# A change to a kernel

A Trainium2 kernel in raw Bass for eight cores. Each change is traced through the code before it is run; then its result is given, and at the end why.

## The inputs

From the reference program:

~~~python
D_MODEL = 1024
BATCH = 8
SEQ = 2048
DEPTH = 2
HEAD_DIM = 64
CONV_CH = D_MODEL // 4
LRU_WIDTH = D_MODEL // 4
LRU_HEADS = LRU_WIDTH // HEAD_DIM
ATT_WIDTH = D_MODEL // 2
ATT_HEADS = ATT_WIDTH // HEAD_DIM
D_MIX = CONV_CH + LRU_WIDTH + ATT_WIDTH
D_IN_PROJ = 2 * CONV_CH + 2 * LRU_WIDTH + 3 * ATT_WIDTH
IN_SPLITS = (CONV_CH, 2 * CONV_CH, 2 * CONV_CH + LRU_WIDTH, 2 * CONV_CH + 2 * LRU_WIDTH,
             2 * CONV_CH + 2 * LRU_WIDTH + ATT_WIDTH, 2 * CONV_CH + 2 * LRU_WIDTH + 2 * ATT_WIDTH)
CONV_KERNEL = 31
LRU_CONV_KERNEL = 4
LRU_C = 8.0
DILATED_PATTERNS = ((128, 1), (512, 4), (2048, 16))
ROPE_THETA = 10000.0
N_MEM = 256
MEM_HEADS = 4
MEM_HEAD_DIM = D_MODEL // MEM_HEADS
D_FF = 2816
FFN_CONV_KERNEL = 3
EPS = 1e-6
def setup_inputs(seed: int = 0) -> dict:
    key = jax.random.key(seed)
    ks = iter(jax.random.split(key, 40))
    L = DEPTH
    f32 = jnp.float32
    def nrm(shape, fan_in):
        return jax.random.normal(next(ks), shape, f32) * (fan_in ** -0.5)
    def gain(shape):
        return 1.0 + 0.05 * jax.random.normal(next(ks), shape, f32)
    def bias(shape):
        return 0.02 * jax.random.normal(next(ks), shape, f32)
    x = jax.random.normal(next(ks), (BATCH, SEQ, D_MODEL), f32)
    mem = jax.random.normal(next(ks), (BATCH, N_MEM, D_MODEL), f32)
    u = jax.random.uniform(next(ks), (L, LRU_WIDTH), f32, 0.9, 0.999)
    a0 = u ** (1.0 / LRU_C)
    lru_lambda = jnp.log(a0) - jnp.log1p(-a0)
    blk = LRU_WIDTH // LRU_HEADS
    return {
        "x": x,
        "mem": mem,
        "g_mix_pre": gain((L, D_MODEL)),
        "w_in": nrm((L, D_MODEL, D_IN_PROJ), D_MODEL),
        "conv_w": nrm((L, CONV_KERNEL, CONV_CH), CONV_KERNEL),
        "conv_b": bias((L, CONV_CH)),
        "conv_ln_g": gain((L, CONV_CH)),
        "conv_ln_b": bias((L, CONV_CH)),
        "lru_conv_w": nrm((L, LRU_CONV_KERNEL, LRU_WIDTH), LRU_CONV_KERNEL),
        "lru_conv_b": bias((L, LRU_WIDTH)),
        "lru_w_a": nrm((L, LRU_HEADS, blk, blk), blk),
        "lru_b_a": bias((L, LRU_WIDTH)),
        "lru_w_i": nrm((L, LRU_HEADS, blk, blk), blk),
        "lru_b_i": bias((L, LRU_WIDTH)),
        "lru_lambda": lru_lambda,
        "w_out": nrm((L, D_MIX, D_MODEL), D_MIX),
        "g_mix_post": gain((L, D_MODEL)),
        "g_mem_pre": gain((L, D_MODEL)),
        "g_mem_kv": gain((L, D_MODEL)),
        "w_mem_q": nrm((L, D_MODEL, D_MODEL), D_MODEL),
        "w_mem_kv": nrm((L, D_MODEL, 2 * D_MODEL), D_MODEL),
        "w_mem_o": nrm((L, D_MODEL, D_MODEL), D_MODEL),
        "g_mem_post": gain((L, D_MODEL)),
        "g_ffn_pre": gain((L, D_MODEL)),
        "w_up": nrm((L, D_MODEL, 2 * D_FF), D_MODEL),
        "ffn_conv_w": nrm((L, FFN_CONV_KERNEL, 2 * D_FF), FFN_CONV_KERNEL),
        "ffn_conv_b": bias((L, 2 * D_FF)),
        "w_down": nrm((L, D_FF, D_MODEL), D_FF),
        "g_ffn_post": gain((L, D_MODEL)),
    }
~~~

## The kernel

This version passes the check below. Parts that the changes do not touch are left out, as marked.

~~~python
import contextlib
import numpy as np
import concourse.bass as bass
import concourse.mybir as mybir
from concourse.bass_utils import run_bass_kernel_spmd
F32 = mybir.dt.float32
BF16 = mybir.dt.bfloat16
AF = mybir.ActivationFunctionType
ALU = mybir.AluOpType
S = 2048
D = 1024
NL = 2
TB = 512
NTB = 4
NMEM = 256
DFF = 2816
NGC = 22
HT = 1024
# ... lines 19 to 23 left out
for _n, _w in [("g_mix_pre", 8), ("g_mix_post", 8), ("g_mem_pre", 8), ("g_mem_kv", 8), ("g_mem_post", 8),
               ("g_ffn_pre", 8), ("g_ffn_post", 8), ("conv_w", 64), ("conv_b", 2), ("conv_ln_g", 2),
               ("conv_ln_b", 2), ("lru_conv_w", 8), ("lru_conv_b", 2), ("lru_b_a", 2), ("lru_b_i", 2),
               ("lru_lambda", 2), ("ffn_conv_w", 132), ("ffn_conv_b", 44)]:
    PC[_n] = _o
    _o += _w
NPAR = -(-_o // 8) * 8
W_IN_EXT = 2560
SEMAPHORES = ["setup_sp", "setup_pool", "masks", "xin0", "xin1", "xin2", "xin3", "xin4", "sqv", "xst0", "xst1", "xre0", "xre1", "consts", "full", "sq", "rs", "h", "x",
# ... lines 33 to 39 stand in the diff
    return slice(h * HT, (h + 1) * HT)
class Book:
    def __init__(self, handles, past):
        self.handles, self.past = handles, past
        self.count = {s: 0 for s in handles}
        self.spot = {}
        self.seen = {}
        self.bank_of, self.in_bank, self.next_bank, self.held = {}, {}, 0, {}
        self.rings, self.slot_of = {}, {}
    def hit(self, sem, *events, by=1):
        self.count[sem] += by
        for e in events:
            self.spot[e] = (sem, self.count[sem])
        return self.handles[sem], by
    def due(self, engine, *events):
        args = []
        for e in events:
            if self.past is None:
                continue
            sem, value = self.past.spot[e]
            if self.seen.get((engine, sem), 0) < value:
                self.seen[(engine, sem)] = value
                args.append((self.handles[sem], value))
        return args
    def open_tile(self, tile, banks=1, hold=False, at=None):
        b = self.next_bank if at is None else at
        while at is None and b % banks or any(b + i in self.held for i in range(banks)):
            b = (b + 1) % 8
        self.next_bank = (b + banks) % 8
        emptied = []
        for i in range(b, b + banks):
            if i in self.in_bank and ("emptied", self.in_bank[i]) not in emptied:
                emptied.append(("emptied", self.in_bank[i]))
            self.in_bank[i] = tile
            if hold:
                self.held[i] = tile
        self.bank_of[tile] = b
        return b, emptied
    def close_tile(self, tile):
        self.held = {b: t for b, t in self.held.items() if t != tile}
    def bank(self, tile):
        return self.bank_of[tile] if self.past is None else self.past.bank_of[tile]
    def take(self, ring, n, key):
        held = self.rings.setdefault(ring, [])
        i = len(held)
        held.append(key)
        self.slot_of[(ring, key)] = i % n
        return i % n, [held[i - n]] if i >= n else []
    def slot(self, ring, key):
        return (self if self.past is None else self.past).slot_of.get((ring, key), 0)
class Weave:
    def __init__(self):
        self.sides = []
    def add(self, side, delay=0, every=1):
        one = [side, delay, every]
        self.sides.append(one)
        return one
# ... lines 97 to 99 left out
    def tick(self):
        for one in list(self.sides):
            if one[1] > 0:
                one[1] -= 1
            else:
                one[1] = one[2] - 1
                self.step(one)
    def finish(self, *some):
        for one in (some or list(self.sides)):
            while one in self.sides:
                self.step(one)
class Weights:
# ... lines 112 to 120 left out
        self.index = {w: n for n, w in enumerate(self.order)}
        self.asked = 0
    def slot(self, w):
        return self.index[w] % 4
def program(nc, bk, wts, dr, sb, psum):
    ps = [psum[:, b * TB:(b + 1) * TB] for b in range(8)]
    XH, HH, PAR, MSK, MEAN, IDENT, CST = (sb[n] for n in ("XH", "HH", "PAR", "MSK", "MEAN", "IDENT", "CST"))
    SQY, SQX, RS, WS = (sb[n] for n in ("SQY", "SQX", "RS", "WS"))
    WV, VS, GW, CSN, RT, QT, KT, VR, PP, P2, OS, R2, CA = (
        sb[n] for n in ("WV", "VS", "GW", "CSN", "RT", "QT", "KT", "VR", "PP", "P2", "OS", "R2", "CA"))
    UPB, STG, X4, TAPS, EYE, SGT, AC, BG, BX = (sb[n] for n in ("UPB", "STG", "X4", "TAPS", "EYE", "SGT", "AC", "BG", "BX"))
# ... lines 132 to 138 stand in the diff
        c = PC[name] + i
        return PAR[:, l, c:c + 1]
    def pair(b):
        return psum[:, b * TB:b * TB + HT]
    def yf(h, c):
        return YFH[h][:, c, :] if c < 4 else YFX[h][:, c - 4, :]
    def mixed(kc):
        return CA[:, kc, :] if kc < 2 else (BG[:, kc - 2, :] if kc < 4 else QT[:, kc - 4, :])
# ... lines 147 to 154 left out
    def pe_stat_y(pe, nm):
        tile = ("norm", nm)
        b, emptied = bk.open_tile(tile, 2, hold=True)
        for c in range(8):
            for w in bk.due("pe", ("consts",), ("sq", nm, c), *(emptied if c == 0 else [])):
                pe.wait_ge(*w)
            for tq in range(2):
                mm = pe.matmul(ps[b + tq], MEAN, SQY[:, bk.slot("sqy", (nm, c)), tbs(tq)], start=c == 0, stop=c == 7)
            mm.then_inc(*bk.hit("full", ("sq_used", nm, c), *([("full", tile)] if c == 7 else [])))
            yield
        bk.close_tile(tile)
    def pe_stat_x(pe, nm):
        tile = ("norm", nm)
        b, emptied = bk.open_tile(tile, 2, hold=True)
        for c in range(8):
            for tq in range(2):
                for w in bk.due("pe", ("consts",), ("sq", nm, c, tq), *(emptied if c == 0 else [])):
                    pe.wait_ge(*w)
                pe.matmul(ps[b + tq], MEAN, SQX[:, bk.slot("sqx", (nm, c, tq)), :], start=c == 0, stop=c == 7).then_inc(
                    *bk.hit("full", ("sq_used", nm, c, tq), *([("full", tile)] if c == 7 and tq == 1 else [])))
            yield
        bk.close_tile(tile)
    def act_root(act, nm, width=HT):
        tile = ("norm", nm)
        b = bk.bank(tile)
        slot, prev = bk.take("rs", 2, nm)
        for w in bk.due("act", ("consts",), ("full", tile), *[("rs_used", key) for key in prev]):
            act.wait_ge(*w)
        act.activation(out=RS[:, slot, 0:width], in_=psum[:, b * TB:b * TB + width], func=AF.Ln, bias=EPSAP, scale=1.0).then_inc(
            *bk.hit("rs", ("rs_ln", nm), ("emptied", tile)))
        for w in bk.due("act", ("rs_ln", nm)):
            act.wait_ge(*w)
        act.activation(out=RS[:, slot, 0:width], in_=RS[:, slot, 0:width], func=AF.Exp, scale=-0.5).then_inc(
            *bk.hit("rs", ("rs", nm)))
# ... lines 189 to 191 left out
    def act_pre(act, nm):
        l, kind, h = nm
        for c in range(8):
            for tq in range(2):
                slot, prev = bk.take("sqx", 4, (nm, c, tq))
# ... lines 197 to 200 left out
                act.activation(out=SQX[:, slot, :], in_=XH[h][:, c, tbs(tq)], func=AF.Square).then_inc(
# ... lines 202 to 206 left out
    def dve_first(dve):
        for c in range(8):
# ... lines 209 to 211 left out
            dve.tensor_tensor(out=SQX[:, bk.slot("sqx", (FIRST, c, 1)), :], in0=x, in1=x, op=ALU.mult).then_inc(
# ... lines 213 to 221 left out
    def dve_pre(dve, nm):
        l, kind, h = nm
        for c in range(8):
            for w in bk.due("dve", ("rs", nm), x_made(nm, c), *h_free(nm)):
                dve.wait_ge(*w)
            dve.scalar_tensor_tensor(out=HH[h][:, c, :], in0=XH[h][:, c, :], scalar=par(l, "g_" + kind, c),
                                     in1=RS[:, bk.slot("rs", nm), :], op0=ALU.mult, op1=ALU.mult).then_inc(
                *bk.hit("h", ("h", l, kind, c, h), *([("rs_used", nm)] if c == 7 else [])))
            yield
    def dve_post(dve, nm, src):
        l, kind, h = nm
        def scale(c):
            for w in bk.due("dve", ("rs", nm), ("y", l, kind, h, c)):
                dve.wait_ge(*w)
            dve.scalar_tensor_tensor(out=src(h, c), in0=src(h, c), scalar=par(l, "g_" + kind, c), in1=RS[:, bk.slot("rs", nm), :],
                                     op0=ALU.mult, op1=ALU.mult).then_inc(
                *bk.hit("ynorm", ("ynorm", nm, c), *([("rs_used", nm)] if c == 7 else [])))
        scale(0)
        for c in range(8):
            if c < 7:
                scale(c + 1)
            for w in bk.due("dve", ("ynorm", nm, c), *([("x_back", l, h)] if kind == "mix_post" else [])):
                dve.wait_ge(*w)
            dve.tensor_tensor(out=XH[h][:, c, :], in0=XH[h][:, c, :], in1=src(h, c), op=ALU.add).then_inc(
                *bk.hit("x", ("x", nm, c), ("y_used", l, kind, h, c)))
            yield
    def run(side):
        for _ in side:
            pass
# ... lines 251 to 253 left out
    def by(side, n):
# ... lines 255 to 257 left out
    def pe_proj(pe, tile, w, rhs, events, used=False):
        b, emptied = bk.open_tile(tile)
        s = wts.slot(w)
        for kc in range(8):
            for x in bk.due("pe", *((("w", w), *emptied) if kc == 0 else ()), *events(kc)):
                pe.wait_ge(*x)
            mm = pe.matmul(ps[b], WS[:, s, kc, :], rhs(kc), start=kc == 0, stop=kc == 7)
        mm.then_inc(*bk.hit("full", ("full", tile), *([("w_used", w)] if used else [])))
    def pe_half(pe, tile, w, rhs, events):
        b, emptied = bk.open_tile(tile, 2)
        s = wts.slot(w)
        for tq in range(2):
            for kc in range(8):
                for x in bk.due("pe", *((("w", w), *emptied) if kc + tq == 0 else ()), *events(kc)):
                    pe.wait_ge(*x)
                mm = pe.matmul(ps[b + tq], WS[:, s, kc, :], rhs(kc, tq), start=kc == 0, stop=kc == 7)
        mm.then_inc(*bk.hit("full", ("full", tile), ("w_used", w)))
# ... lines 275 to 281 left out
    def pool_feed(pool, last):
        while wts.asked <= min(last, len(wts.order) - 1):
# ... lines 284 to 287 left out
            pool.dma_start(out=WS[:, n % 4, :, :], in_=w_source(w)).then_inc(*bk.hit("ws%d" % (n % 4), ("w", w), by=16))
# ... lines 289 to 294 left out
        for oc in range(8):
            pe_half(pe, ("y", l, kind, h, oc), (wname, l, h, oc), lambda kc, tq: src(kc)[:, tbs(2 * h + tq)], lambda kc: mixed_made(l, h, kc))
            weave.tick()
    def act_y(act, l, kind, h, oc, dst, before):
        tile = ("y", l, kind, h, oc)
        nm = (l, kind, h)
        slot, prev = bk.take("sqy", 2, (nm, oc))
        for w in bk.due("act", ("full", tile), *[("sq_used", *key) for key in prev]):
            act.wait_ge(*w)
        act.activation(out=SQY[:, slot, :], in_=pair(bk.bank(tile)), func=AF.Square).then_inc(*bk.hit("sq", ("sq", nm, oc)))
        for w in bk.due("act", *before):
            act.wait_ge(*w)
        act.copy(out=dst(h, oc), in_=pair(bk.bank(tile))).then_inc(*bk.hit("y", tile, ("emptied", tile)))
    def act_proj_out(act, weave, l, kind, h, free):
        for oc in range(8):
# ... lines 310 to 317 left out
        for i, (g, tq) in enumerate(GROUPS):
# ... lines 319 to 342 left out
    def pe_v(pe, l, blk):
        tile = ("v", l, blk)
        h, i = blk // 8, blk % 8
        b, emptied = bk.open_tile(tile)
        for kc in range(8):
            for w in bk.due("pe", *((("wv", l), *emptied) if kc == 0 else ()), ("h", l, "mix_pre", kc, h)):
                pe.wait_ge(*w)
            mm = pe.matmul(ps[b], HH[h][:, kc, 128 * i:128 * i + 128], WV[:, kc, :], start=kc == 0, stop=kc == 7)
        mm.then_inc(*bk.hit("full", ("full", tile)))
    def act_project(act, weave, l, h):
# ... lines 353 to 381 left out
        for ch in range(2):
            for tq in range(2):
                tb = 2 * h + tq
                tile = ("a_gate", l, ch, tb)
                before = [("glu", l, *glu_at(4 * h + 2 * ch + tq - 2))] if 4 * h + 2 * ch + tq >= 2 else []
# ... lines 387 to 393 left out
        for tq in range(2):
# ... lines 395 to 400 left out
        for tq in range(2):
# ... lines 402 to 419 left out
        for i, (g, tq) in enumerate(GROUPS):
# ... lines 421 to 482 left out
        n, slot = rotation(h, g, tq, qk)
# ... lines 484 to 520 left out
        for tq in range(2):
# ... lines 522 to 539 left out
        for i, (g, tq) in enumerate(GROUPS):
# ... lines 541 to 555 left out
        sp.dma_start(out=dr["xd"][h, c], in_=XH[h][:, c, :]).then_inc(*bk.hit("xst%d" % h, ("x_stored", l, h), by=16))
# ... lines 557 to 559 left out
    LAST = {20 * p + 7 + 4 * m: (p, m) for p in range(4) for m in range(4)}
# ... lines 561 to 596 left out
        b, emptied = bk.open_tile(tile, 2, at=2 * (t % 2))
# ... lines 598 to 607 left out
        mm.then_inc(*bk.hit("full", ("full", tile)))
# ... lines 609 to 646 left out
        mm.then_inc(*bk.hit("full", ("pv_done", l, u), *([("full", tile), ("full", sums)] if t in LAST else []),
                            *([("v_used", l, p, pat)] if m == 3 and i == 1 else [])))
# ... lines 649 to 677 left out
            mm.then_inc(*bk.hit("full", ("full", tile)))
    def pe_ln(pe, l, tb, kind):
        tile = (kind, l, tb)
        b, emptied = bk.open_tile(tile, at=7)
# ... lines 682 to 685 left out
        mm.then_inc(*bk.hit("full", ("full", tile)))
# ... lines 687 to 697 left out
            mm.then_inc(*bk.hit("full", ("full", tile), *([("lru_full", l, it)] if a else [])))
    def pe_gate(pe, l, it, n):
        ch, hf = it_at(it)
        a, tq = n // 2, n % 2
        tile = ("lru", l, it, n)
        b, emptied = bk.open_tile(tile, at=6)
# ... lines 704 to 706 left out
            *bk.hit("full", ("full", tile), *([("lru_full", l, it)] if n == 3 else [])))
# ... lines 708 to 769 left out
        tile = ("norm", l, tb)
# ... lines 771 to 773 left out
            *bk.hit("rs", ("ln_ln", l, tb), ("emptied", tile)))
# ... lines 775 to 815 left out
        a, tq = n // 2, n % 2
# ... lines 817 to 847 left out
        before = [("lru_full", l, it - 1)] if it % 2 else [("full", ("norm", (l - 1, "ffn_post", 1)))] if it == 0 and l else []
# ... lines 849 to 907 left out
        for at, name in ((8, "lru_b_a"), (10, "lru_b_i"), (12, "conv_ln_g"), (14, "conv_ln_b")):
# ... lines 909 to 944 left out
    def dve_tap(dve, l, it, j):
# ... lines 946 to 948 left out
        if j == 0:
# ... lines 950 to 953 left out
            else:
                before = [("y_used", l - 1, "ffn_post", 1, 7)] if l else []
# ... lines 956 to 997 left out
        for h, c, before in ([(0, c, [("u", l, 3, 3), *[("x4", l, n) for n in (5, 6, 7)]]) for c in range(6)] + [(0, 6, [("cat", l, 1, 2)])] + [(1, c, [("lru_out", l, 3)]) for c in range(4)]
                             + [(0, 7, [("full", ("conv", l, 1, 3))])] + [(1, c, [("full", ("conv", l, 1, 3))]) for c in range(4, 8)]):
# ... lines 1000 to 1003 left out
    def sp_taps(sp, l, n):
        tb, ch = n // 2, n % 2
        before = [("full", ("conv", l, ch_, tb_)) for tb_, ch_ in [((n - 3) // 2, (n - 3) % 2)] if n >= 3]
        for w in bk.due("sp", ("upad", l), *[("glu", l, ch, i) for i in range(tb + 1)], ("h", l, "mix_pre", 7, 1), *stored(l, 1), *before):
            sp.wait_ge(*w)
        for c in range(4):
            for i in range(4):
                at = 2 + i + TB * tb
# ... lines 1012 to 1014 left out
    def sp_values(sp, l, n):
        p, pat = n // 3, (2, 0, 1)[n % 3]
        slot, prev = bk.take("vr", 5, (p, pat)) if l == 0 else (bk.slot("vr", (p, pat)), [((n - 5) // 3, (2, 0, 1)[(n - 5) % 3])] if n >= 5 else [])
        before = [("v_used", l, *key) for key in prev]
# ... lines 1019 to 1032 left out
        sp.dma_start(out=dst.rearrange("p (m r) c -> p m r c", m=4) if pat == 1 else dst, in_=src).then_inc(
            *bk.hit("vr%d" % slot, ("v_in", l, p, pat), by=16))
    def pe_kv_stat(pe, l):
        nm = (l, "kv", 0)
        b, emptied = bk.open_tile(("norm", nm), hold=True)
        for c in range(8):
            for w in bk.due("pe", ("sq", nm, c), *(emptied if c == 0 else [])):
                pe.wait_ge(*w)
            mm = pe.matmul(ps[b][:, 0:NMEM], MEAN, SQX[:, bk.slot("sqx", (nm, c)), 0:NMEM], start=c == 0, stop=c == 7)
# ... lines 1042 to 1044 left out
                    bk.close_tile(("norm", nm))
# ... lines 1046 to 1052 left out
    def pe_kv(pe, l, name, i):
        tile = (name, l, i)
        b, emptied = bk.open_tile(tile)
        for o in range(2):
            oc = 2 * i + o
            for kc in range(8):
                for w in bk.due("pe", *emptied, ("wk", l, name, oc // 2), ("memn", l, kc)):
                    pe.wait_ge(*w)
                mm = pe.matmul(ps[b][:, NMEM * o:NMEM * o + NMEM], WK[:, oc, kc, :], MN[:, kc, :], start=kc == 0, stop=kc == 7)
        mm.then_inc(*bk.hit("full", ("full", tile)))
    def pe_a(pe, l, hd, d):
        tile = ("am", l, hd, d)
        b, emptied = bk.open_tile(tile, 2)
        for dd in range(4):
            for j in (2 * hd, 2 * hd + 1):
                for w in bk.due("pe", *emptied, ("w", ("mq", l, j)), ("km", l, hd)):
                    pe.wait_ge(*w)
                mm = pe.matmul(ps[b + dd // 2][:, NMEM * (dd % 2):NMEM * (dd % 2) + NMEM], w_tile(("mq", l, j))[:, 4 * d + dd, :], KM[:, j, :],
                               start=j % 2 == 0, stop=j % 2 == 1)
        mm.then_inc(*bk.hit("full", ("full", tile), *([("w_used", ("mq", l, j)) for j in (2 * hd, 2 * hd + 1)] if d else [])))
    def pe_b(pe, l, hd, kt):
        tile = ("bm", l, 2 * hd + kt)
        b, emptied = bk.open_tile(tile, 2)
        for n in range(2):
            for j in (2 * hd, 2 * hd + 1):
                for w in bk.due("pe", *emptied, ("w", ("mo", l, j)), ("vm", l, hd)):
                    pe.wait_ge(*w)
                mm = pe.matmul(ps[b + n], VM[:, j, 128 * kt:128 * kt + 128], w_tile(("mo", l, j))[:, 4 * n:4 * n + 4, :].rearrange("p a c -> p (a c)"),
                               start=j % 2 == 0, stop=j % 2 == 1)
        mm.then_inc(*bk.hit("full", ("full", tile), *([("w_used", ("mo", l, j)) for j in (2 * hd, 2 * hd + 1)] if kt else [])))
    def pe_scores_mem(pe, weave, l, h, hd):
        for kt in range(2):
            tile = ("cs", l, h, hd, kt)
            b, emptied = bk.open_tile(tile, 2)
            at = NMEM * hd + 128 * kt
            for tq in range(2):
                for dc in range(8):
                    for w in bk.due("pe", *emptied, ("am", l, hd, dc // 4), ("h", l, "mem_pre", dc, h)):
                        pe.wait_ge(*w)
                    mm = pe.matmul(ps[b + tq], AM[:, dc, at:at + 128], HH[h][:, dc, tbs(tq)], start=dc == 0, stop=dc == 7)
            mm.then_inc(*bk.hit("full", ("full", tile)))
            weave.tick()
    def pe_den_mem(pe, l, h, hd):
        tile = ("cd", l, h, hd)
        b, emptied = bk.open_tile(tile, 2)
        for kt in range(2):
            for tq in range(2):
                for w in bk.due("pe", *emptied, ("pm", l, h, hd, kt)):
                    pe.wait_ge(*w)
                mm = pe.matmul(ps[b + tq], MEAN, PM[:, 2 * hd + kt, tbs(tq)], start=kt == 0, stop=kt == 1)
        mm.then_inc(*bk.hit("full", ("full", tile)))
# ... lines 1104 to 1108 left out
    def pe_y_part(pe, l, h, oc, kcs, b, emptied):
        for tq in range(2):
            for kc in kcs:
                for w in bk.due("pe", *emptied, ("bm", l, kc), ("pn", l, h, kc // 2, kc % 2)):
                    pe.wait_ge(*w)
                mm = pe.matmul(ps[b + tq], BM[:, kc, 128 * oc:128 * oc + 128], PM[:, kc, tbs(tq)], start=kc == 0, stop=kc == 7)
        if kcs[-1] == 7:
            mm.then_inc(*bk.hit("full", ("full", ("y", l, "mem_post", h, oc))))
    def pe_y(pe, weave, l, h):
# ... lines 1118 to 1122 left out
        at = {}
        for oc in range(2):
# ... lines 1125 to 1129 left out
        at[2] = bk.open_tile(("y", l, "mem_post", h, 2), 2, at=bk.bank(("cd", l, h, 3)))
# ... lines 1131 to 1137 left out
        for oc in range(3, 8):
            pe_y_part(pe, l, h, oc, range(8), *bk.open_tile(("y", l, "mem_post", h, oc), 2))
            weave.tick()
    def act_kv_norm(act, l):
        nm = (l, "kv", 0)
        for c in range(8):
            slot, prev = bk.take("sqx", 4, (nm, c))
            for w in bk.due("act", ("memx", l), *[("sq_used", *key) for key in prev]):
                act.wait_ge(*w)
            act.activation(out=SQX[:, slot, 0:NMEM], in_=MT[:, c, :], func=AF.Square).then_inc(*bk.hit("sq", ("sq", nm, c)))
# ... lines 1148 to 1153 left out
    def act_kv(act, l, name, i):
# ... lines 1155 to 1157 left out
        act.copy(out=(KM if name == "km" else VM)[:, 2 * i:2 * i + 2, :].rearrange("p a t -> p (a t)"), in_=ps[bk.bank(tile)]).then_inc(
            *bk.hit(name, (name, l, i), ("emptied", tile)))
    def act_a(act, l, hd, d):
        tile = ("am", l, hd, d)
        for w in bk.due("act", ("full", tile)):
            act.wait_ge(*w)
        act.copy(out=AM[:, 4 * d:4 * d + 4, NMEM * hd:NMEM * hd + NMEM], in_=pair(bk.bank(tile)).rearrange("p (a t) -> p a t", a=4)).then_inc(
            *bk.hit("am", ("am", l, hd, d), ("emptied", tile)))
    def act_b_mem(act, l, kc):
        tile = ("bm", l, kc)
        for w in bk.due("act", ("full", tile)):
            act.wait_ge(*w)
        act.copy(out=BM[:, kc, :], in_=pair(bk.bank(tile))).then_inc(*bk.hit("bm", ("bm", l, kc), ("emptied", tile)))
    def act_s(act, weave, l, h):
        for hd in range(4):
            for kt in range(2):
# ... lines 1174 to 1176 left out
                act.activation(out=PM[:, 2 * hd + kt, :], in_=pair(bk.bank(tile)), func=AF.Exp, scale=1.0 / 16.0).then_inc(
# ... lines 1178 to 1181 left out
    def act_den_mem(act, l, h, hd):
# ... lines 1183 to 1186 left out
        act.activation(out=DN[:, n % 2, :], in_=pair(bk.bank(tile)), func=AF.Ln, scale=float(D)).then_inc(
            *bk.hit("den", ("den_ln", l, h, hd), ("emptied", tile)))
        for w in bk.due("act", ("den_ln", l, h, hd)):
            act.wait_ge(*w)
        act.activation(out=DN[:, n % 2, :], in_=DN[:, n % 2, :], func=AF.Exp, scale=-1.0).then_inc(*bk.hit("den", ("den", l, h, hd)))
    def dve_kv_norm(dve, l):
        nm = (l, "kv", 0)
        for c in range(8):
            for w in bk.due("dve", ("rs", nm), ("memx", l)):
                dve.wait_ge(*w)
            dve.scalar_tensor_tensor(out=MN[:, c, :], in0=MT[:, c, :], scalar=par(l, "g_mem_kv", c), in1=RS[:, bk.slot("rs", nm), 0:NMEM],
                                     op0=ALU.mult, op1=ALU.mult).then_inc(*bk.hit("memn", ("memn", l, c), *([("rs_used", nm)] if c == 7 else [])))
    def dve_share(dve, l, h, hd):
        for kt in range(2):
# ... lines 1201 to 1203 left out
            dve.tensor_tensor(out=p, in0=p, in1=DN[:, hd % 2, :], op=ALU.mult).then_inc(*bk.hit("pn", ("pn", l, h, hd, kt)))
    def pool_wk(pool, l, name, i, *before):
        for w in bk.due("pool", *before):
            pool.wait_ge(*w)
        oc = 2 * i + 8 * (name == "vm")
        pool.dma_start(out=WK[:, 2 * i:2 * i + 2, :, :], in_=dr["w_mkv"][l, oc:oc + 2].rearrange("a p k c -> p a k c")).then_inc(
            *bk.hit("wk%d" % i, ("wk", l, name, i), by=16))
    def pool_cross(pool, l):
# ... lines 1212 to 1215 left out
        for i in range(2):
            for w in bk.due("pool", ("full", ("y", l, "mix_post", 1, 7))):
                pool.wait_ge(*w)
            pool.dma_start(out=WQ[:, 2 * i:2 * i + 2, :, :], in_=dr["w_mq"][l, 4 + 2 * i:6 + 2 * i].rearrange("a p k c -> p a k c")).then_inc(
# ... lines 1220 to 1224 left out
        for i in range(2):
            for w in bk.due("pool", ("y_used", l, "mix_post", 1, 4 + i)):
                pool.wait_ge(*w)
            pool.dma_start(out=WO[:, 2 * i:2 * i + 2, :, :], in_=dr["w_mo"][l, 4 + 2 * i:6 + 2 * i].rearrange("a p k c -> p a k c")).then_inc(
# ... lines 1229 to 1231 left out
    DOWN = [(0, 0), (1, 0), (0, 1), (1, 1)] + [(oc, part) for oc in range(2, 8) for part in range(2)]
    HG = NGC // 2
# ... lines 1234 to 1236 left out
        for gc, which in UP:
# ... lines 1238 to 1240 left out
    def pe_down(pe, weave, l, h):
        at = {}
        for n, (oc, part) in enumerate(DOWN):
            tile = ("y", l, "ffn_post", h, oc)
            b, emptied = at.get(oc) or bk.open_tile(tile, 2)
            at[oc] = (b, [])
            n += len(DOWN) * h
            for tq in range(2):
                for i in range(HG):
                    gc = HG * part + i
                    for w in bk.due("pe", ("wd", l, n), *emptied, ("g", l, h, gc)):
                        pe.wait_ge(*w)
                    mm = pe.matmul(ps[b + tq], WD[:, n % 3, i, :], G[:, gc, tbs(tq)], start=gc == 0, stop=gc == NGC - 1)
# ... lines 1254 to 1259 stand in the diff
            tile = ("up", l, h, gc, which)
            b = bk.bank(tile)
            free = [("g", l, h, gc - 2)] if gc >= 2 else ([("g", l, 0, NGC - 2 + gc)] if h else [])
            for w in bk.due("act", ("full", tile), *free):
                act.wait_ge(*w)
            if h == 0:
                act.copy(out=FIX[:, cc, 0:2], in_=psum[:, b * TB + HT - 2:b * TB + HT]).then_inc(*bk.hit("halo", ("halo", l, cc)))
            out = conv_buf(gc, which)
            if h:
                for w in bk.due("act", ("fix", l)):
                    act.wait_ge(*w)
                for t in range(2):
                    act.activation(out=out[:, t:t + 1], in_=psum[:, b * TB + t:b * TB + t + 1], func=AF.Identity, bias=FIX[:, cc, t:t + 1],
                                   scale=par(l, "ffn_conv_w", 3 * cc + 2))
            act.activation(out=out[:, 2 * h:HT], in_=psum[:, b * TB + 2 * h:b * TB + HT], func=AF.Identity, bias=par(l, "ffn_conv_b", cc),
                           scale=par(l, "ffn_conv_w", 3 * cc + 2)).then_inc(*bk.hit("ug", ("ug", tile)))
# ... lines 1276 to 1279 left out
    def act_gelu(act, l, h, gc):
        for w in bk.due("act", ("conv", ("up", l, h, gc, 0))):
            act.wait_ge(*w)
        act.activation(out=conv_buf(gc, 0), in_=conv_buf(gc, 0), func=AF.Gelu_apprx_tanh).then_inc(*bk.hit("gelu", ("gelu", l, h, gc)))
    def act_down(act, weave, l, h):
        for oc in range(8):
            act_y(act, l, "ffn_post", h, oc, yf, yf_free(l, h, oc))
            weave.tick()
# ... lines 1288 to 1291 left out
    def dve_up(dve, weave, l, h):
        for gc, which in UP:
# ... lines 1294 to 1299 left out
            dve.scalar_tensor_tensor(out=out[:, 1:HT], in0=psum[:, b * TB:b * TB + HT - 1], scalar=par(l, "ffn_conv_w", 3 * cc + 1),
                                     in1=out[:, 1:HT], op0=ALU.mult, op1=ALU.add).then_inc(*bk.hit("tap", ("tap", tile)))
            for w in bk.due("dve", ("tap", tile)):
                dve.wait_ge(*w)
            dve.scalar_tensor_tensor(out=out[:, 2:HT], in0=psum[:, b * TB:b * TB + HT - 2], scalar=par(l, "ffn_conv_w", 3 * cc),
                                     in1=out[:, 2:HT], op0=ALU.mult, op1=ALU.add).then_inc(
                *bk.hit("tap", ("conv", tile), ("emptied", tile)))
            weave.tick()
    def dve_fix(dve, l):
# ... lines 1309 to 1314 left out
        dve.tensor_tensor(out=FIX[:, :, 0], in0=FIX[:, :, 0], in1=w0, op=ALU.mult).then_inc(*bk.hit("fix", ("fix_a", l)))
# ... lines 1316 to 1318 left out
        dve.tensor_tensor(out=FIX[:, :, 0], in0=FIX[:, :, 0], in1=FIX[:, :, 2], op=ALU.add).then_inc(*bk.hit("fix", ("fix_b", l)))
# ... lines 1320 to 1323 left out
        ins.then_inc(*bk.hit("fix", ("fix", l)))
    def pool_wd(pool, l, n):
        oc, part = DOWN[n % len(DOWN)]
        if n == 0:
            before = [("full", ("y", l, "mem_post", 1, 7))]
        else:
            before = [("wd_used", l, n - 3)] if n >= 3 else []
        for w in bk.due("pool", *before):
            pool.wait_ge(*w)
        pool.dma_start(out=WD[:, n % 3, :, :], in_=dr["w_dn"][l, oc, :, HG * part:HG * part + HG, :]).then_inc(
            *bk.hit("wd%d" % (n % 3), ("wd", l, n), by=16))
    def pool_product(pool, l, h, gc):
        before = []
        if gc == 0:
            before = [("full", ("y", l, "ffn_post", 0, 7))] if h else []
# ... lines 1339 to 1358 stand in the diff
            weave = Weave()
            for l in range(NL):
                for h in range(2):
                    pe_project(pe, weave, l, h)
                pe_mix(pe, l)
                weave.add(pe_stat_y(pe, (l, "mix_post", 0)), 1)
                kv = weave.add(pe_kv_stat(pe, l), 4)
                pe_proj_out(pe, weave, l, "out", "mix_post", 0, mixed)
                weave.finish(kv)
                weave.add(pe_stat_y(pe, (l, "mix_post", 1)), 1)
# ... lines 1369 to 1389 left out
                weave.add(pe_stat_x(pe, (l, "ffn_pre", 0)), 3)
                pe_s(pe, weave, l, 1)
                pe_y(pe, weave, l, 1)
                weave.finish()
                weave.add(pe_stat_x(pe, (l, "ffn_pre", 1)), 6, 3)
                pe_up(pe, weave, l, 0)
                weave.finish()
                weave.add(pe_stat_y(pe, (l, "ffn_post", 0)), 1)
                pe_down(pe, weave, l, 0)
                if l + 1 < NL:
# ... lines 1400 to 1408 stand in the diff
            for l in range(NL):
                for h in range(2):
                    act_project(act, weave, l, h)
                act_mix(act, l)
                weave.add(act_kv_norm(act, l), 3)
                act_proj_out(act, weave, l, "mix_post", 0, lambda c: [])
                weave.finish()
                act_root(act, (l, "mix_post", 0))
                weave.add(act_pre(act, (l, "mem_pre", 0)), 2)
# ... lines 1418 to 1442 left out
                act_proj_out(act, weave, l, "mem_post", 1, lambda c: [("y_used", l, "mem_post", 0, c)] if c >= 4 else [])
                weave.finish()
                weave.add(act_root_side(act, (l, "mem_post", 1)), 1)
                weave.add(act_pre(act, (l, "ffn_pre", 1)), 5, 3)
                act_up(act, weave, l, 0)
                weave.finish()
                act_down(act, weave, l, 0)
                weave.add(act_root_side(act, (l, "ffn_post", 0)), 1)
                if l + 1 < NL:
# ... lines 1452 to 1459 stand in the diff
            dve.memset(CST[:, 0:1], EPS)
            dve.memset(CST[:, 1:2], 1.0)
            for w in bk.due("dve", ("par",)):
                dve.wait_ge(*w)
            dve.memset(MEAN, 1.0 / D).then_inc(*bk.hit("consts", ("consts",)))
            for l in range(NL):
                for h in range(2):
                    dve_project(dve, weave, l, h)
# ... lines 1468 to 1485 left out
                run(pre)
                weave.add(dve_post(dve, (l, "mem_post", 1), yt), 3, 3)
                dve_up(dve, weave, l, 0)
                weave.finish()
                dve_fix(dve, l)
                run(dve_pre(dve, (l, "ffn_pre", 1)))
                weave.add(dve_post(dve, (l, "ffn_post", 0), yf), 3, 4)
                dve_up(dve, weave, l, 1)
# ... lines 1494 to 1500 stand in the diff
                pool_project(pool, l)
                pool_cross(pool, l)
                for h in range(2):
                    pool_ffn(pool, l, h)
        @block.sync
        def _(sp):
            for l in range(NL):
                sp.dma_start(out=PAR[:, l, :], in_=dr["par"][l]).then_inc(*bk.hit("setup_sp", ("par",), by=16))
            for c in range(8):
                sp.dma_start(out=XH[0][:, c, :], in_=dr["xT"][c * 128:(c + 1) * 128, hts(0)]).then_inc(
                    *bk.hit("xin%d" % (c // 2), ("x_in", 0, c // 2), by=16))
            for l in range(NL):
                for c in range(8 if l else 0):
                    sp_store_x(sp, l, 0, c)
# ... lines 1515 to 1532 stand in the diff
    xb = put("XA", [128, 8, HT], F32, xa)
    ha = put("XB", [128, 8, HT], F32, xb)
    o = put("HA", [128, 8, HT], BF16, ha)
    o = put("HB", [128, 8, HT], BF16, o)
    t["XH"], t["HH"] = [t["XA"], t["XB"]], [t["HA"], t["HB"]]
    o = put("PAR", [128, NL, NPAR], F32, o)
    o = put("MEAN", [128, 128], BF16, o)
    o = put("CST", [128, 24], F32, o)
# ... lines 1541 to 1595 left out
    put("WK", [128, 8, 8, 128], BF16, o)
    o = put("BM", [128, 8, D], BF16, o)
    put("DN", [128, 2, HT], F32, o)
    o = put("G", [128, NGC, HT], BF16, z)
    o = put("YFX0", [128, 4, HT], F32, o)
    o = put("WD", [128, 3, NGC // 2, 128], BF16, o)
    put("YFX1", [128, 4, HT], F32, o)
    o = put("GT", [128, 2, HT], F32, o)
# ... lines 1604 to 1609 stand in the diff
    dr = {}
    for name, shape in (("xT", [D, S]), ("memT", [D, NMEM]), ("par", [NL, 128, NPAR]), ("w_in", [NL, W_IN_EXT // 128, 128, 8, 128]),
                        ("gw", [NL, 4, 128, 128]), ("w_out", [NL, 8, 128, 8, 128]), ("w_mq", [NL, 8, 128, 8, 128]),
                        ("w_mkv", [NL, 16, 128, 8, 128]), ("w_mo", [NL, 8, 128, 8, 128]), ("w_up", [NL, 2 * NGC, 128, 8, 128]),
                        ("w_dn", [NL, 8, 128, NGC, 128]), ("cos", [128, S]), ("sin", [128, S]), ("msk", [128, 3 * TB]),
                        ("ident", [128, 160])):
        dr[name] = nc.dram_tensor(name, shape, F32, kind="ExternalInput").ap()
    dr["vd"] = nc.dram_tensor("vd", [4, S, 128], BF16).ap()
    dr["xd"] = nc.dram_tensor("xd", [2, 8, 128, HT], F32).ap()
    dr["outT"] = nc.dram_tensor("outT", [D, S], F32, kind="ExternalOutput").ap()
    with contextlib.ExitStack() as es:
        sb = sbuf_map(nc)
        psum = es.enter_context(nc.psum_tensor("psum", [128, 8 * TB], F32))
        handles = {s: es.enter_context(nc.semaphore("s_" + s)) for s in SEMAPHORES}
        bk = Book(handles, past)
# ... lines 1625 to 1644 left out
def _prep_shared(inp):
# ... lines 1646 to 1649 left out
        for base in (1024, 1536):
# ... lines 1651 to 1655 left out
    par = np.zeros((NL, 128, NPAR), np.float32)
# ... lines 1657 to 1683 left out
        "par": par, "w_in": tile_w(w_in_ext), "gw": gw, "w_out": tile_w(f(inp["w_out"])), "w_mq": np.ascontiguousarray(f(inp["w_mem_q"]).transpose(0, 2, 1)).reshape(NL, 8, 128, 8, 128),
        "w_mkv": tile_w(f(inp["w_mem_kv"])), "w_mo": f(inp["w_mem_o"]).reshape(NL, 8, 128, 8, 128), "w_up": tile_w(f(inp["w_up"])),
        "w_dn": tile_w(f(inp["w_down"])), "cos": cosT, "sin": sinT, "msk": msk,
# ... lines 1687 to 1702 left out
~~~

## The check

Each version is built for the chip and then run in the instruction-level simulator with its race detector on. The run must end, and the outputs must be finite and agree with the reference within bounds. A version can fail by a data race, a semaphore race, a deadlock, NaN or inf, wrong values, a read of memory that it has not written, or a refusal by the build. The simulator fills memory that was never written with NaN and refuses most reads of bytes that still belong to an earlier tile. The race detector takes semaphore waits and drains, with what follows from them, as order. Queue order serves between TensorE's matmuls and transposes, except in the row-tile case below; on another engine it does not order a compute instruction's write after an earlier compute instruction's read, whatever the distance. It also counts as data races, when nothing orders them, two engines on one PSUM bank and 32-partition quadrant, reads included; two matmuls from different row tiles of one tiling mode into one bank and quadrant; and two Pool instructions in which different Q7 cores both read or both write the same 16 partitions, the cores being counted from each operand's start partition. A wait on an engine's compute instruction covers its earlier compute instructions. Most reads of SBUF or PSUM bytes last written under another tensor's name are refused, padding included.

## Change 1, to the kernel above

~~~diff
--- before.py
+++ after.py
@@ -33,7 +33,7 @@
               "y", "ynorm", "ws0", "ws1", "ws2", "ws3", "wv", "gw", "csn0", "csn1", "rope", "rot", "mv0", "mv1", "mv2", "mv3", "xf0", "xf1", "xf2", "vs", "vd0", "vd1",
               "vr0", "vr1", "vr2", "vr3", "vr4", "pexp", "pmask", "o_out", "rinv", "attn", "diag", "glu_s", "glu", "conv", "ln", "silu",
               "bx", "bg", "lam", "lamv", "u", "ub", "gate", "decay", "beta", "a2", "sqp", "lru", "memx", "memn", "km", "vm", "pm",
-              "den", "pn", "am", "bm", "wk0", "wk1", "wk2", "wk3", "wq0", "wq1", "wo0", "wo1", "ug", "halo", "tap", "gelu", "fix", "g", "wd0", "wd1", "wd2", "out"]
+              "den", "pn", "am", "bm", "wk0", "wk1", "wk2", "wk3", "wq0", "wq1", "wo0", "wo1", "ug", "halo", "tap", "gelu", "fix", "g", "wd0", "wd1", "wd2", "wl0", "wl1", "wl2", "wl3", "wl4", "wl5", "wl6", "wl7", "out"]
 def tbs(tb):
     return slice(tb * TB, (tb + 1) * TB)
 def hts(h):
@@ -132,7 +132,7 @@
     UBS, US, T1S, T2S, T3S = (sb[n] for n in ("UBS", "US", "T1S", "T2S", "T3S"))
     SQ = SQY.rearrange("p a t -> p (a t)").rearrange("p (a t) -> p a t", a=4)
     MT, MN, KM, VM, AM, BM, PM, DN, WK, WQ, WO = (sb[n] for n in ("MT", "MN", "KM", "VM", "AM", "BM", "PM", "DN", "WK", "WQ", "WO"))
-    G, WD, GT, UU, YFX, FIX = (sb[n] for n in ("G", "WD", "GT", "UU", "YFX", "FIX"))
+    G, WD, GT, UU, YFX, FIX, WL = (sb[n] for n in ("G", "WD", "GT", "UU", "YFX", "FIX", "WL"))
     YFH = [HH[h].rearrange("p c t -> p (c t)").bitcast(F32).rearrange("p (c t) -> p c t", c=4) for h in range(2)]
     EPSAP, ONEAP = CST[:, 0:1], CST[:, 1:2]
     def par(l, name, i=0):
@@ -1254,6 +1254,73 @@
             mm.then_inc(*bk.hit("full", ("wd_used", l, n), *([("full", tile)] if part else [])))
             if part:
                 weave.tick()
+    LASTN = [(NL - 1, "ffn_post", 1, tq) for tq in range(2)]
+    def pe_stat_last(pe, tq):
+        nm = LASTN[tq]
+        tile = ("norm", nm)
+        b, emptied = bk.open_tile(tile, hold=True)
+        for c in range(8):
+            for w in bk.due("pe", ("sq", nm, c), *(emptied if c == 0 else [])):
+                pe.wait_ge(*w)
+            pe.matmul(ps[b], MEAN, SQY[:, bk.slot("sqy", (nm, c)), 0:TB], start=c == 0, stop=c == 7).then_inc(
+                *bk.hit("full", ("sq_used", nm, c), *([("full", tile)] if c == 7 else [])))
+            yield
+        bk.close_tile(tile)
+    def pe_down_last(pe, weave):
+        l = NL - 1
+        for tq in range(2):
+            at = {}
+            for oc, part in DOWN:
+                tile = ("y", l, "ffn_post", 1, oc, tq)
+                b, emptied = at.get(oc) or bk.open_tile(tile)
+                at[oc] = (b, [])
+                for gc in range(HG * part, HG * part + HG):
+                    for w in bk.due("pe", ("wl", oc), *emptied, ("g", l, 1, gc)):
+                        pe.wait_ge(*w)
+                    mm = pe.matmul(ps[b], WL[oc][:, gc, :], G[:, gc, tbs(tq)], start=gc == 0, stop=gc == NGC - 1)
+                if part:
+                    mm.then_inc(*bk.hit("full", ("full", tile)))
+                    weave.tick()
+                    if oc == 0:
+                        weave.add(pe_stat_last(pe, tq), 1)
+        weave.finish()
+    def act_down_last(act, weave):
+        l = NL - 1
+        for tq in range(2):
+            nm = LASTN[tq]
+            for oc in range(8):
+                tile = ("y", l, "ffn_post", 1, oc, tq)
+                slot, prev = bk.take("sqy", 2, (nm, oc))
+                for w in bk.due("act", ("full", tile), *[("sq_used", *key) for key in prev]):
+                    act.wait_ge(*w)
+                act.activation(out=SQY[:, slot, 0:TB], in_=ps[bk.bank(tile)], func=AF.Square).then_inc(*bk.hit("sq", ("sq", nm, oc)))
+                act.copy(out=yf(1, oc)[:, tbs(tq)], in_=ps[bk.bank(tile)]).then_inc(*bk.hit("y", tile, ("emptied", tile)))
+                weave.tick()
+            if tq == 0:
+                weave.add(act_last_root(act, tq), 1)
+        weave.finish()
+        act_root(act, LASTN[1], TB)
+    def act_last_root(act, tq):
+        act_root(act, LASTN[tq], TB)
+        yield
+    def dve_post_last(dve, tq):
+        l = NL - 1
+        nm = LASTN[tq]
+        def scale(c):
+            for w in bk.due("dve", ("rs", nm), ("y", l, "ffn_post", 1, c, tq)):
+                dve.wait_ge(*w)
+            y = yf(1, c)[:, tbs(tq)]
+            dve.scalar_tensor_tensor(out=y, in0=y, scalar=par(l, "g_ffn_post", c), in1=RS[:, bk.slot("rs", nm), 0:TB],
+                                     op0=ALU.mult, op1=ALU.mult).then_inc(
+                *bk.hit("ynorm", ("ynorm", nm, c), *([("rs_used", nm)] if c == 7 else [])))
+        scale(0)
+        for c in range(8):
+            if c < 7:
+                scale(c + 1)
+            for w in bk.due("dve", ("ynorm", nm, c)):
+                dve.wait_ge(*w)
+            dve.tensor_tensor(out=XH[1][:, c, tbs(tq)], in0=XH[1][:, c, tbs(tq)], in1=yf(1, c)[:, tbs(tq)], op=ALU.add).then_inc(
+                *bk.hit("x", ("x", nm, c)))
     def act_up(act, weave, l, h):
         for gc, which in UP:
             cc = gc + NGC * which
@@ -1339,20 +1406,39 @@
         for w in bk.due("pool", ("gelu", l, h, gc), ("conv", ("up", l, h, gc, 1)), *before):
             pool.wait_ge(*w)
         pool.tensor_tensor(out=G[:, gc, :], in0=conv_buf(gc, 0), in1=conv_buf(gc, 1), op=ALU.mult).then_inc(*bk.hit("g", ("g", l, h, gc)))
+    def pool_wl(pool, oc):
+        if oc < 2:
+            before = [("y_used", NL - 1, "ffn_post", 0, 3)]
+        elif oc == 2:
+            before = [("wd_used", NL - 1, n) for n in range(len(DOWN) - 3, len(DOWN))]
+        elif oc < 5:
+            before = [("y_used", NL - 1, "ffn_post", 0, 7)]
+        else:
+            before = [("out", 0, 4)]
+        for w in bk.due("pool", *before):
+            pool.wait_ge(*w)
+        pool.dma_start(out=WL[oc], in_=dr["w_dn"][NL - 1, oc]).then_inc(*bk.hit("wl%d" % oc, ("wl", oc), by=16))
     def pool_ffn(pool, l, h):
         nd = len(DOWN)
+        last = (l, h) == (NL - 1, 1)
         for gc in range(NGC):
             n = wts.index[("up", l, h, gc, 0)]
             pool_feed(pool, n + 4)
             if gc:
                 pool_product(pool, l, h, gc - 1)
             pool_feed(pool, n + 5)
-            if gc == 14:
+            if gc == 14 and not last:
                 for n in range(3):
                     pool_wd(pool, l, nd * h + n)
+            if last and gc in (12, 14, 16, 19, 20):
+                pool_wl(pool, (12, 14, 16, 19, 20).index(gc))
         pool_product(pool, l, h, NGC - 1)
-        for n in range(3, nd):
-            pool_wd(pool, l, nd * h + n)
+        if last:
+            for oc in range(5, 8):
+                pool_wl(pool, oc)
+        else:
+            for n in range(3, nd):
+                pool_wd(pool, l, nd * h + n)
     with nc.Block() as block:
         @block.tensor
         def _(pe):
@@ -1400,9 +1486,12 @@
                     weave.add(pe_stat_x(pe, (l + 1, "mix_pre", 0)), 7, 4)
                 pe_up(pe, weave, l, 1)
                 weave.finish()
-                weave.add(pe_stat_y(pe, (l, "ffn_post", 1)), 1)
-                pe_down(pe, weave, l, 1)
-                weave.finish()
+                if l + 1 < NL:
+                    weave.add(pe_stat_y(pe, (l, "ffn_post", 1)), 1)
+                    pe_down(pe, weave, l, 1)
+                    weave.finish()
+                else:
+                    pe_down_last(pe, weave)
         @block.scalar
         def _(act):
             weave = Weave()
@@ -1452,8 +1541,11 @@
                     weave.add(act_pre(act, (l + 1, "mix_pre", 0)), 6, 4)
                 act_up(act, weave, l, 1)
                 weave.finish()
-                act_down(act, weave, l, 1)
-                act_root(act, (l, "ffn_post", 1))
+                if l + 1 < NL:
+                    act_down(act, weave, l, 1)
+                    act_root(act, (l, "ffn_post", 1))
+                else:
+                    act_down_last(act, weave)
         @block.vector
         def _(dve):
             weave = Weave()
@@ -1494,7 +1586,8 @@
                 weave.finish()
                 if l + 1 < NL:
                     run(dve_pre(dve, (l + 1, "mix_pre", 0)))
-            run(dve_post(dve, (NL - 1, "ffn_post", 1), yf))
+            for tq in range(2):
+                dve_post_last(dve, tq)
         @block.gpsimd
         def _(pool):
             for l in range(NL):
@@ -1515,18 +1608,23 @@
                 for h in range(2):
                     sp_project(sp, l, h)
                 sp_mix(sp, l)
-            for h in range(2):
+            for c in range(8):
+                for w in bk.due("sp", ("x", (NL - 1, "ffn_post", 0), c)):
+                    sp.wait_ge(*w)
+                sp.dma_start(out=dr["outT"][c * 128:(c + 1) * 128, hts(0)], in_=XH[0][:, c, :]).then_inc(*bk.hit("out", ("out", 0, c), by=16))
+            for tq in range(2):
                 for c in range(8):
-                    for w in bk.due("sp", ("x", (NL - 1, "ffn_post", h), c)):
+                    for w in bk.due("sp", ("x", LASTN[tq], c)):
                         sp.wait_ge(*w)
-                    sp.dma_start(out=dr["outT"][c * 128:(c + 1) * 128, hts(h)], in_=XH[h][:, c, :]).then_inc(*bk.hit("out", ("out",), by=16))
-            sp.wait_ge(bk.handles["out"], 16 * 16)
+                    sp.dma_start(out=dr["outT"][c * 128:(c + 1) * 128, tbs(2 + tq)], in_=XH[1][:, c, tbs(tq)]).then_inc(*bk.hit("out", ("out", 1, c), by=16))
+            sp.wait_ge(bk.handles["out"], 24 * 16)
 def sbuf_map(nc):
     base = -(-nc.sbuf_base // 64) * 64
     t = {}
     def put(name, shape, dtype, offset):
         n = int(np.prod(shape[1:])) * (4 if dtype == F32 else 2)
         t[name] = nc.alloc_sbuf_tensor_at(name, shape, dtype, offset=offset)[:]
+        t[name + "_at"] = offset
         return offset + n
     o = base
     xa = base
@@ -1604,6 +1702,12 @@
     o = put("UU", [128, 2, HT], F32, o)
     o = put("FIX", [128, 2 * NGC, 3], F32, o)
     t["YFX"] = [t["YFX0"], t["YFX1"]]
+    t["WL"] = []
+    for base, n in ((t["HA_at"], 2), (t["WD_at"], 1), (t["YFX0_at"], 2), (xa, 3)):
+        for i in range(n):
+            name = "WL%d" % len(t["WL"])
+            put(name, [128, NGC, 128], BF16, base + i * NGC * 256)
+            t["WL"].append(t[name])
     return t
 def build_once(past):
     nc = bass.Bass("TRN2", target_bir_lowering=False)
~~~

### Trace

1. Hunks in order.
- Semaphores wl0 to wl7 are added (roughly 104 names, against the 256 on the core, of which some are reserved), and `WL` is unpacked.
- `pe_stat_last`, `pe_down_last`, `act_down_last` and `dve_post_last` split the last FFN-down by 512 columns, using single PSUM banks and half of SQY and RS.
- `pool_wl` loads eight whole w_dn columns, [128, 22, 128] in bf16. `pool_ffn` calls it at gc 12, 14, 16, 19, 20 and after the last product.
- The PE, ACT and DVE bodies branch for the last layer.
- SP stores half 0 by chunk, then the quarters, with events ("out", 0, c) and ("out", 1, c).
- `sbuf_map` places WL over HA, WD, YFX0 and XA.

2. Placement. One WL is 22·256 = 5632 bytes. HA holds 16384, so WL0 and WL1 end at 11264. WD is 3·11·256 = 8448, so WL2 covers slots 0 and 1. YFX0 is 16384, so WL3 and WL4 fit. WL5 to WL7 take 16896 bytes from xa; at 4096 bytes per XH[0] chunk they cover chunks 0 to 3 and 512 bytes of chunk 4. The offsets are multiples of 32. No total grows.

3. Is each old tenant gone before its WL load?
- WL0 and WL1: `("y_used", NL - 1, "ffn_post", 0, 3)` comes after the DVE reads of yf(0, 0..3), which lie in HA.
- WL2: the waits on wd_used 13, 14 and 15 cover the three WD slots.
- WL3 and WL4: y_used 7 covers YFX0.
- WL5 to WL7: `before = [("out", 0, 4)]` is meant to cover the stores of chunks 0 to 4. The space is right; the meaning of this wait is taken up in step 9.

4. Shape and dtype. `in_=dr["w_dn"][NL - 1, oc]` is [128, 22, 128] F32 into bf16, a cast, issued from Pool. The Trainium skill's DMA page ties a cast to the GpSimd queue, so this is legal. The matmul takes WL[oc][:, gc, :] of [128, 128] and a moving operand 512 wide into one bank. PE waits ("wl", oc), one DMA per semaphore at 16, so no read precedes its write.

5. PSUM for `pe_down_last`. DOWN starts (0,0), (1,0), (0,1), (1,1), so oc 0 and oc 1 are open together in different banks. Their groups start at gc 0 and stop at 21. Number tiles p = 0..15 over both tq. The tq 0 statistic is added after tick p=0, spends its delay at p=1, and handles c = 0..7 at p = 2..9. It closes at p=10, listed before the second statistic's first step. Can the ring stall? The tile at p needs a bank emptied about seven tiles back. ACT at p-7 needs sq_used p-9, which PE issued after tile p-7. That is already behind PE, so no cycle forms. `weave.finish()` runs the rest of the second statistic.

6. ACT side. Square takes a two-slot SQY ring and waits sq_used from two entries back. The tq 0 root runs at tick p=9, after ACT has squared chunks 6 and 7 of tq 0, while PE's statistics 6 and 7 come at p = 8 and 9. Statistic 7 needs only sq 7, so ACT's wait is met. `act_root(..., TB)` reads one bank, matching the one-bank tile, and its Ln supplies "emptied".

7. The dropped `yf_free` call. Does the ACT copy into yf(1, oc) overwrite live data? For oc below 4 it writes HB, read by the up matmuls. "full" of a down tile is later on PE, and matmuls complete in order. For oc 4 to 7 it writes YFX1, which overlaps GT and UU (8192 + 8192 bytes). The tile waits ("g", l, 1, gc) up to gc 21, so every Pool product has read GT and UU. DVE's taps and ACT's gelu precede those products through Pool's waits. The copy is covered.

8. DVE and RS. scale(c) waits the rs and y events; the add waits ynorm c. LASTN[0] and LASTN[1] use the two RS slots. The slot taken by LASTN[1] was held by (1, "ffn_post", 0), whose rs_used is hit at c 7. The x events of LASTN are waited by SP per chunk. 8 + 16 = 24 stores, and the final wait is 384, so the total is right.

9. What does ("out", 0, 4) resolve to? SP's loop runs `then_inc(*bk.hit("out", ("out", 0, c), by=16))`. c=0 records 16, c=1 32, c=4 80, c=5 96, c=7 128; the quarters go on to 384. So Pool does wait_ge(out, 80). Can other increments supply that 80? Before each store SP waits only ("x", (NL - 1, "ffn_post", 0), c), a DVE event. It waits for no earlier store. Stores 5, 6 and 7 can therefore be issued while stores 0 to 4 are in flight, and nothing makes them follow Pool's wait.

10. Following it: each store spreads over up to 16 engines, each adding 1. The Trainium skill's DMA page says completion is not FIFO per issuing engine, and that two DMAs in flight on one semaphore can let a threshold pass with an earlier one unfinished; it asks for one semaphore per in-flight slot. Say store 4 has given 12 and store 5 has given 4: the value is 64 + 16 = 80 and Pool goes on. WL5 to WL7 then overwrite chunks that may still be read. Might timing close it? DVE spaces the x events by weave ticks, but spacing is not an order, and no wait ties store 5 behind store 4.

11. The older printed shared semaphores differ. xin counts two stores and its event resolves to both, xst's event resolves to the last of eight, and the old "out" had only the terminal wait at the full 256. A wait in the middle of a stream of in-flight DMAs is new here.

12. Deadlock through Pool. dve_post of half 0 has delay 3 and every 4, so c=3 runs at tick 16 (about gc 7 or 8) and c=7 at tick 32 (about gc 16). Pool's calls at gc 12 and gc 19 come later, and the out wait comes after all products. No cycle appears.

13. Weighing: banks, rings, shapes and tenancy hold. The one fault is Pool's wait for 80 on "out", which increments of stores 5 to 7 can meet. It stands in the program on every schedule, while the DMA overwriting XH[0] is its possible consequence. The likely first report is a semaphore race, with a data race on XA second.

Verdict before the run: it fails with a semaphore race (chance of passing: 14 in 100).

### Result

The version failed with a semaphore race.

~~~text
SemaphoreRace: Pool (I-21328) waits for semaphore $203 s_out >= 80, which can be met by SP (I-22117) (incremented it to 16), SP (I-22119) (incremented it to 32), SP (I-22121) (incremented it to 48), SP (I-22123) (incremented it to 64), SP (I-22125) (incremented it to 80) and also by SP (I-22123) (incremented it to 64), SP (I-22125) (incremented it to 80), SP (I-22127) (incremented it to 96), SP (I-22129) (incremented it to 112), SP (I-22131) (incremented it to 128): on hardware the wait may pass after either.
~~~

## Trying a fix

Steps 9 and 10 found it: Pool's s_out >= 80, meant for SP stores 0 to 4, can also be met by SP stores 3 to 7. Those five need their own semaphore, whose total is 80; the final wait must split into 80 and 19 * 16.

~~~diff
--- before.py
+++ after.py
@@ -34,5 +34,5 @@
               "vr0", "vr1", "vr2", "vr3", "vr4", "pexp", "pmask", "o_out", "rinv", "attn", "diag", "glu_s", "glu", "conv", "ln", "silu",
               "bx", "bg", "lam", "lamv", "u", "ub", "gate", "decay", "beta", "a2", "sqp", "lru", "memx", "memn", "km", "vm", "pm",
-              "den", "pn", "am", "bm", "wk0", "wk1", "wk2", "wk3", "wq0", "wq1", "wo0", "wo1", "ug", "halo", "tap", "gelu", "fix", "g", "wd0", "wd1", "wd2", "wl0", "wl1", "wl2", "wl3", "wl4", "wl5", "wl6", "wl7", "out"]
+              "den", "pn", "am", "bm", "wk0", "wk1", "wk2", "wk3", "wq0", "wq1", "wo0", "wo1", "ug", "halo", "tap", "gelu", "fix", "g", "wd0", "wd1", "wd2", "wl0", "wl1", "wl2", "wl3", "wl4", "wl5", "wl6", "wl7", "out", "out_wl"]
 def tbs(tb):
     return slice(tb * TB, (tb + 1) * TB)
@@ -1612,5 +1612,6 @@
                 for w in bk.due("sp", ("x", (NL - 1, "ffn_post", 0), c)):
                     sp.wait_ge(*w)
-                sp.dma_start(out=dr["outT"][c * 128:(c + 1) * 128, hts(0)], in_=XH[0][:, c, :]).then_inc(*bk.hit("out", ("out", 0, c), by=16))
+                sp.dma_start(out=dr["outT"][c * 128:(c + 1) * 128, hts(0)], in_=XH[0][:, c, :]).then_inc(
+                    *bk.hit("out_wl" if c < 5 else "out", ("out", 0, c), by=16))
             for tq in range(2):
                 for c in range(8):
@@ -1618,5 +1619,6 @@
                         sp.wait_ge(*w)
                     sp.dma_start(out=dr["outT"][c * 128:(c + 1) * 128, tbs(2 + tq)], in_=XH[1][:, c, tbs(tq)]).then_inc(*bk.hit("out", ("out", 1, c), by=16))
-            sp.wait_ge(bk.handles["out"], 24 * 16)
+            sp.wait_ge(bk.handles["out_wl"], 5 * 16)
+            sp.wait_ge(bk.handles["out"], 19 * 16)
 def sbuf_map(nc):
     base = -(-nc.sbuf_base // 64) * 64
~~~

Only stores 0 to 4 raise the new semaphore, so its 80 needs all five and no later store can fill in. The event of chunk 4 still resolves to 80, and the other 3 + 16 stores total 304. The two final waits match these counts. One more semaphore fits. The remaining risk is a data race in the reused space that the semaphore race hid; the printed waits appear to cover it. Chance of passing: 86 in 100.

The patched version passed the check.

The pass confirms that the separate count on `out_wl` closes the race, and that no data race on XA is left in the patched version; the patched version was not run on a chip. The patch cures the fault. It adds no wait between stores, keeps all of change 1, and costs one semaphore and one end wait. The second SP wait has no run of its own. No other printed place needs the same mending.

## Why change 1 failed

The Trainium skill's DMA page gives the rule: HWDGE completion is not FIFO per issuing engine, and a threshold on a semaphore shared by DMAs in flight can pass before an earlier one has landed. A threshold is sound where every increment that it does not count is ordered after the wait, or after the increments that it counts.

Before the change nothing waited in the middle of the stream: "out" had one wait, 16 × 16 = 256, its full total, and no DMA reused XA after the stores. The quarter stores are no second supply for Pool's wait: their x events depend, through the statistic, on oc 5 to 7, whose weights Pool loads after it.

A chip could be harmed: WL5 to WL7 would overwrite the part of XA that a late store may still be reading. That corruption was not run.

The trace in hindsight. The verdict before the run was right, and steps 9 and 10 decided it: the threshold stands on a semaphore that three further unordered stores raise.

Step 11 is false where it says "xin counts two stores": in the printed loop each of xin0 to xin3 counts two loads of `dr["xT"]` into XH[0], 32 in all.

Step 12's gc estimates rest on the order of UP, which is left out. Step 8's claim about the earlier holder of the RS slot also rests partly on left-out ACT lines.

The pass of the patched version settles the doubts on banks, rings, tenancy and deadlock for the simulator. The data race on XA, ranked second in step 13, was not reported for the failing version. The patched version does not have it, since 80 on `out_wl` means that all five stores have landed.

To carry over. When a change adds a wait partway through a run of DMAs that share one semaphore, check whether each DMA that the threshold does not count is ordered after the wait, or after the completion of the DMAs that it counts. If neither holds, the threshold does not prove that the earlier ones have landed.
